# A change to a kernel

A Trainium2 kernel in raw Bass. Each change is traced through the code before it is run; then its result is given, and at the end why.

## The inputs

From the reference program:

~~~python
D_MODEL = 2048
BATCH = 1
SEQ = 256
DEPTH = 1
CHUNK = 64
N_BRANCH = 4
BRANCH_WIDTH = D_MODEL // 2
POOL_WIDTH = BRANCH_WIDTH
POOL_WINDOWS = (2, 4, 8, 16)
POOL_GROUP = POOL_WIDTH // len(POOL_WINDOWS)
SSD_INNER = BRANCH_WIDTH
SSD_HEADDIM = 64
SSD_HEADS = SSD_INNER // SSD_HEADDIM
SSD_STATE = 128
SSD_GROUPS = 4
SSD_HPG = SSD_HEADS // SSD_GROUPS
SSD_CONV = 4
SSD_CONV_DIM = SSD_INNER + 2 * SSD_GROUPS * SSD_STATE
SSD_NORM_GROUPS = SSD_GROUPS
HGRN_KDIM = 128
HGRN_HEADS = BRANCH_WIDTH // HGRN_KDIM
HGRN_VDIM = BRANCH_WIDTH // HGRN_HEADS
HGRN_KEY_WIDTH = HGRN_HEADS * HGRN_KDIM
HGRN_VAL_WIDTH = HGRN_HEADS * HGRN_VDIM
MEM_TOKENS = 256
MEM_HEADS = 4
MEM_WIDTH = BRANCH_WIDTH
MEM_HEAD_DIM = MEM_WIDTH // MEM_HEADS
IN_SPLITS = (POOL_WIDTH, SSD_INNER, SSD_CONV_DIM, SSD_HEADS,
             HGRN_KEY_WIDTH, HGRN_KEY_WIDTH, HGRN_VAL_WIDTH, HGRN_VAL_WIDTH,
             MEM_WIDTH, N_BRANCH * D_MODEL)
IN_COLS = sum(IN_SPLITS)
N_EXPERTS = 64
~~~

The reference program's inputs, by name, type and shape:

~~~text
x: float32 [1, 256, 2048]
mem: float32 [1, 256, 2048]
w_in: float32 [1, 2048, 17424]
conv_w: float32 [1, 4, 2048]
conv_b: float32 [1, 2048]
dt_bias: float32 [1, 16]
a_log: float32 [1, 16]
d_skip: float32 [1, 16]
ssd_norm: float32 [1, 1024]
pool_w: float32 [1, 4, 256, 256]
pool_scale: float32 [1, 1024]
hgrn_lb: float32 [1, 1024]
hgrn_norm: float32 [1, 128]
w_mem_kv: float32 [1, 2048, 2048]
w_branch: float32 [1, 4, 1024, 2048]
w_o: float32 [1, 2048, 2048]
ln1_g: float32 [1, 2048]
ln1_b: float32 [1, 2048]
w_router: float32 [1, 2048, 64]
router_bias: float32 [1, 64]
w_exp_gate: float32 [1, 64, 2048, 256]
w_exp_up: float32 [1, 64, 2048, 256]
w_exp_down: float32 [1, 64, 256, 2048]
w_sh_gate: float32 [1, 2048, 256]
w_sh_up: float32 [1, 2048, 256]
w_sh_down: float32 [1, 256, 2048]
ln2_g: float32 [1, 2048]
ln2_b: float32 [1, 2048]
~~~

## The kernel

This version passes the check below. Parts that the changes do not touch are left out, as marked.

~~~python
import concourse.bass as bass
from concourse import mybir
from concourse.alu_op_type import AluOpType as ALU
f32 = mybir.dt.float32
f32r = mybir.dt.float32r
i32 = mybir.dt.int32
u8 = mybir.dt.uint8
ACT = mybir.ActivationFunctionType
AX = mybir.AxisListType
P = 128
D = 2048
S = 256
TT = S // P
KT = D // P
PARTS = 4
UK, UC = 8, 256
HALVES = 9
QMEM, POOL, FGT, QRY, XS, BC, OGATE, VAL, ZG = range(HALVES)
UP = 2 * HALVES
DBLK = D // UC
UM = 12
N_X = 4
N_KV = 16
# ... lines 24 to 27 left out
N_D0 = N_S0 + 4
N_UNITS = N_D0 + 2
START = 1
RAW, SPLIT = 3, 2
E = 64
TOPK, GROUPS, TOPG = 8, 8, 4
PAIRS = E // 2
CAP = 64
ROUTED_SCALE = 2.5
MASK_SCORE = -1e4
FE = 256
ALPHA = 2.0 ** 0.25
EPS = 1e-5
LEVELS = 9
NP = 28
def build_trunk(nc, units, params, hnorm, wdt, dtb, alog, poolm, poolw, xtok, lnp, wrt, rbias, wgu, wd, out):
    base = 16512
    def at(name, kb, shape, dt=f32):
        return nc.alloc_sbuf_tensor_at(name, shape, dt, offset=base + int(kb * 1024))
# ... lines 47 to 51 left out
    ident = at("ident", 88, [P, P])
    later = at("later", 88.5, [P, P])
    upto = at("upto", 89, [P, P])
    before = at("before", 89.5, [P, P])
# ... lines 56 to 113 left out
    N_CONST = 14
# ... lines 115 to 121 left out
    htok = at("h", 144, [P, TT, D])
    lng = [at("ln1_gain", 96, [P, D]), at("ln2_gain", 64, [P, D])]
    lnb = [at("ln1_bias", 104, [P, D]), at("ln2_bias", 72, [P, D])]
    bns = at("bns", 204, [P, TT, 4, 6])
# ... lines 126 to 137 left out
    EE = [P, TT, E]
# ... lines 139 to 149 left out
    acc = at("acc", 128, [P, TT, D])
    EP = E + 4
    rank = at("rank", 205.5, [P, TT, EP])
    wgt = at("wgt", 206.25, [P, TT, EP])
    slots = at("slots", 94.75, [P, CAP])
    rounds = at("rounds", 207.25, [P, 1], i32)
    rcnt = at("rcnt", 207.3125, [P, 4])
    wgu_t = [at("wgu0", 0, [P, 4, 4, 2 * FE]), at("wgu1", 160, [P, 4, 4, 2 * FE])]
    wd_t = [at("wd0", 112, [P, 2, D]), at("wd1", 96, [P, 2, D])]
    xg = at("xg", 32, [P, KT, 2 * CAP])
    yehi = at("ye_hi", 40, [P, D], f32r)
    yelo = at("ye_lo", 48, [P, D], f32r)
    pick = at("pick", 56, [P, TT, 2, CAP])
    pickw = at("pickw", 57, [P, TT, 2, CAP])
    pickT = at("pickT", 58, [P, TT, P], f32r)
    pickwT = at("pickwT", 62, [P, TT * P])
    wslot = at("wslot", 63, [P, 1])
    eth = at("eth", 59, [P, FE])
    eact = at("eact", 60, [P, FE])
    eactT = at("eactT", 61, [P, 2, P])
    bank = [nc.alloc_psum_tensor(f"bank{b}", [P, 512], f32) for b in range(8)]
    def sem(name):
        return nc.alloc_semaphore(name)
    raw_full = [sem(f"raw_full{s}") for s in range(RAW)]
    hi_done, lo_done, unit_used = sem("hi_done"), sem("lo_done"), sem("unit_used")
# ... lines 175 to 177 left out
    NH = 8
# ... lines 179 to 209 left out
    og = {n: sem("out_" + n) for n in
         "x_in res_ok ln_in stats_ok sd_ok nrm_ok scaled_ok tr_ps hi_ok lo_ok ln_ch w_in whi_ok wlo_ok".split()}
    rt = {n: sem("router_" + n) for n in "ps sum_ok lg_ps exp_ok sel_ok rk_ps ch rounds_ok ready".split()}
    sh = {n: sem("shared_" + n) for n in "th_ok a_ok hi_ok lo_ok acc_ok ch dps".split()}
    ex = {n: sem("expert_" + n) for n in
         "gu_free wslot_ok y_split pick_ok pickw_ok ga_ps xg_act xg_dve gu_ps th_ok a_ok ch at_ps at_ok pt_ps pt_ok y_ps y_ok "
         "sc_ps acc_ok zero round_end out_ok g2".split()}
    gu_full = [sem(f"expert_gu_full{c}") for c in range(4)]
    d_full = [sem(f"expert_d_full{c}") for c in range(2)]
    VC = 35
# ... lines 220 to 225 left out
    def _(sp):
        for u in range(RAW):
            sp.dma_start(raw[u][:, :], units[u]).then_inc(raw_full[u], 16)
        sp.dma_start(wdt_raw[:, :], wdt).then_inc(dt_in, 16)
        sp.dma_start(par[:, :, :], params).then_inc(par_in, 16)
        sp.dma_start(hnw[:, 0:1], hnorm).then_inc(par_in, 16)
        sp.dma_start(dtbias[:, :], dtb).then_inc(par_in, 16)
        sp.dma_start(aneg[:, :], alog).then_inc(par_in, 16)
        with sp.Fori(1, N_UNITS // RAW) as r:
            for u in range(RAW):
                sp.wait_ge(hi_done, r * RAW + (u + 1 - RAW))
                sp.wait_ge(lo_done, r * RAW + (u + 1 - RAW))
                sp.dma_start(raw[u][:, :], units[r * RAW + u]).then_inc(raw_full[u], 16)
        def load_down(pair):
            for c in range(2):
                for j in range(2):
                    sp.dma_start(wd_t[j][:, c, :], wd[pair * 2 + j, c]).then_inc(d_full[c], 16)
        def load_pair(it, pair):
            for c in range(4):
                for j in range(2):
                    sp.wait_ge(ex["gu_free"], it * 4 + (c - 3) + START)
                    sp.dma_start(wgu_t[j][:, c, :, :], wgu[pair * 2 + j, c]).then_inc(gu_full[c], 16)
            sp.wait_ge(ex["y_ps"], it * 4 + START)
            load_down(pair)
        sp.wait_ge(sh["dps"], 8)
        sp.wait_ge(rt["rounds_ok"], 1)
        load_down(0)
        with sp.Fori(1, PAIRS) as pair:
            load_pair(pair, pair)
        n_rounds = sp.value_load(rounds[0:1, 0:1], min_val=1, max_val=4)
        with sp.If(n_rounds > 1):
            with sp.Fori(1, n_rounds) as b:
                with sp.Fori(0, PAIRS) as pair:
                    load_pair(b * PAIRS + pair, pair)
        for t in range(TT):
            for c in range(2):
                sp.wait_ge(og["scaled_ok"], 4 * TT + t * 4 + c * 2 + 2)
                sl = slice(c * 1024, (c + 1) * 1024)
                sp.dma_start(out[t * P:(t + 1) * P, sl], acc[:, t, sl]).then_inc(ex["out_ok"], 16)
        sp.wait_ge(ex["out_ok"], 32 * TT)
    started = [s[n] for n in "cv_ok cx_ps dec_ps dp_ps gs_ok kk_ok o_ps oss_ps p_ok pt_ps sc_ps vh_ok x_ok x_ps y1_ok "
                             "y_ps yh_ok yp_ps ys_ok yss_ps".split()]
# ... lines 268 to 270 left out
    def _(pool):
# ... lines 272 to 321 left out
        for t in range(TT):
            pool.dma_start(htok[:, t, :], xtok[t * P:(t + 1) * P, :]).then_inc(og["x_in"], 16)
        pool.dma_start(wrt_raw[:, :, :], wrt).then_inc(og["w_in"], 16)
        pool.dma_start(lng[0][:, :], lnp[0].partition_broadcast(P)).then_inc(og["ln_in"], 16)
        pool.dma_start(lnb[0][:, :], lnp[1].partition_broadcast(P)).then_inc(og["ln_in"], 16)
        pool.wait_ge(unit_used, N_UNITS - N_X)
        pool.dma_start(lng[1][:, :], lnp[2].partition_broadcast(P)).then_inc(ex["g2"], 16)
        pool.dma_start(lnb[1][:, :], lnp[3].partition_broadcast(P)).then_inc(ex["g2"], 16)
    @block.tensor
    def _(pe):
        pe.wait_ge(lo_done, N_X)
        pe.wait_ge(const_ok, N_CONST)
        pe.wait_ge(dt_w, 2)
# ... lines 335 to 592 left out
        pe.wait_ge(rt["rounds_ok"], 1)
        pe.wait_ge(sh["acc_ok"], 8)
        n_rounds = pe.value_load(rounds[0:1, 0:1], min_val=1, max_val=4)
        with pe.Fori(0, n_rounds) as b:
            def gather(g):
                pe.wait_ge(ex["pick_ok"], b * (PAIRS + 2) + (g + 1))
                for k4 in range(4):
                    pe.wait_ge(ex[("xg_act", "xg_dve")[k4 % 2]], b * (2 * PAIRS + 2) + (g * 2 + k4 // 2) + START)
                    for k in range(4):
                        for t in range(TT):
                            mi = nc.tensor.matmul(bank[k4 % 2][:, k * P:(k + 1) * P],
                                                  htok[:, t, (4 * k4 + k) * P:(4 * k4 + k + 1) * P],
                                                  pick[:, t, :, :].rearrange("p j s -> p (j s)"),
                                                  start=t == 0, stop=t == TT - 1)
                    mi.then_inc(ex["ga_ps"], 1)
            def scatter(i):
                for t in range(TT):
                    for c in range(4):
                        pe.wait_ge(ex["acc_ok"], b * (8 * PAIRS + 8) + i * 8 + max(0, 4 * t + c - 1) + START)
                        for j, y in enumerate((yehi, yelo)):
                            mi = nc.tensor.matmul(bank[6 + c % 2][:, :], pickT[:, t, :], y[:, c * 512:(c + 1) * 512],
                                                  start=j == 0, stop=j == 1)
                        mi.then_inc(ex["sc_ps"], 1)
            gather(0)
            with pe.Fori(0, PAIRS) as pair:
                it = b * PAIRS + pair
                pe.wait_ge(ex["xg_act"], b * (2 * PAIRS + 2) + (pair * 2 + 2) + START)
                pe.wait_ge(ex["xg_dve"], b * (2 * PAIRS + 2) + (pair * 2 + 2) + START)
                pe.wait_ge(ex["a_ok"], it + START)
                for c in range(4):
                    pe.wait_ge(gu_full[c], it * 32 + 32)
                    for k in range(4):
                        for j in range(2):
                            mi = nc.tensor.matmul(bank[3][CAP * j:CAP * j + CAP, :], xg[:, 4 * c + k, CAP * j:CAP * j + CAP],
                                                  wgu_t[j][:, c, k, :], start=c == 0 and k == 0, stop=c == 3 and k == 3)
                    mi.then_inc(ex["gu_free"], 1)
                gather(pair + 1)
                pe.wait_ge(ex["a_ok"], it + 1 + START)
                pe.wait_ge(ex["pt_ok"], it + START)
                for f in range(2):
                    mi = nc.tensor.transpose(bank[2][:, f * P:(f + 1) * P], eact[:, f * P:(f + 1) * P], ident[:, :])
                mi.then_inc(ex["at_ps"], 1)
                pe.wait_ge(ex["zero"], b * 3 + 3)
                pe.wait_ge(ex["y_split"], it * 4 + START)
                scatter(pair)
                pe.wait_ge(ex["pickw_ok"], it + 1)
                pe.wait_ge(ex["at_ok"], it + 1)
                for t in range(TT):
                    mi = nc.tensor.transpose(bank[2][:, S + t * P:S + (t + 1) * P],
                                             pickw[:, t, :, :].rearrange("p j s -> p (j s)"), ident[:, :])
                mi.then_inc(ex["pt_ps"], 1)
                for c in range(4):
                    pe.wait_ge(ex["y_split"], it * 4 + max(0, c - 1) + START)
                    for f in range(2):
                        pe.wait_ge(d_full[f], it * 32 + 32)
                        for j in range(2):
                            mi = nc.tensor.matmul(bank[4 + c % 2][CAP * j:CAP * j + CAP, :], eactT[:, f, CAP * j:CAP * j + CAP],
                                                  wd_t[j][:, f, c * 512:(c + 1) * 512], start=f == 0, stop=f == 1)
                    mi.then_inc(ex["y_ps"], 1)
            pe.wait_ge(ex["y_split"], b * (4 * PAIRS) + 4 * PAIRS + START)
            pe.wait_ge(ex["pt_ok"], b * PAIRS + PAIRS + START)
            scatter(PAIRS)
    @block.scalar
    def _(act):
# ... lines 657 to 663 left out
        def hi(n, u, count):
            act.wait_ge(raw_full[u % RAW], count)
            act.wait_ge(unit_used, n - N_X - SPLIT + 1)
            nc.scalar.activation(whi[u % SPLIT][:, :], raw[u % RAW][:, :], ACT.Copy).then_inc(hi_done, 1)
# ... lines 668 to 806 left out
        def norm_part(k):
            act.wait_ge(og["stats_ok"], k + 1)
            nc.scalar.activation(bnr[:, :, 1:2], bnr[:, :, 0:1], ACT.Sqrt).then_inc(og["sd_ok"], 1)
# ... lines 810 to 812 left out
        for k2 in range(KT // 2):
            act.wait_ge(og["tr_ps"], k2 + 1)
            nc.scalar.activation(hhi[:, 2 * k2:2 * k2 + 2, :], bank[3 + k2 % 4][:, :].rearrange("p (k t) -> p k t", k=2),
                                 ACT.Copy).then_inc(og["hi_ok"], 1)
        for n in (N_S0, N_S0 + 1):
            hi(n, n, (n // RAW + 1) * 16)
        act.wait_ge(rt["ps"], 1)
        nc.scalar.activation(rsum[:, :], bank[7][:, 0:S], ACT.Copy).then_inc(rt["sum_ok"], 1)
        for n in (N_S0 + 2, N_S0 + 3):
            hi(n, n, (n // RAW + 1) * 16)
        act.wait_ge(rt["lg_ps"], 1)
        nc.scalar.activation(score[:, :, :], bank[7][:, S:S + TT * E].rearrange("p (t e) -> p t e", t=TT), ACT.Exp,
                             scale=-1.0).then_inc(rt["exp_ok"], 1)
        hi(N_D0, N_D0, (N_D0 // RAW + 1) * 16)
        act.wait_ge(unit_used, N_D0 - 2 - N_X)
        nc.scalar.activation(sth[:, :], bank[0][:, :], ACT.Tanh, scale=0.5).then_inc(sh["th_ok"], 1)
        hi(N_D0 + 1, N_D0 + 1, ((N_D0 + 1) // RAW + 1) * 16)
        act.wait_ge(sh["a_ok"], 1)
        nc.scalar.activation(shi[:, :, :], sact[:, :].rearrange("p (c t) -> p c t", c=2), ACT.Copy).then_inc(sh["hi_ok"], 1)
        act.wait_ge(rt["rounds_ok"], 1)
        n_rounds = act.value_load(rounds[0:1, 0:1], min_val=1, max_val=4)
        with act.Fori(0, n_rounds) as b:
            def gathered(g, gu):
                act.wait_ge(ex["gu_free"], gu * 4 + START)
                for k4 in (0, 2):
                    act.wait_ge(ex["ga_ps"], b * (4 * PAIRS + 4) + (g * 4 + k4 + 1) + START)
                    nc.scalar.activation(xg[:, 4 * k4:4 * k4 + 4, :], bank[0][:, :].rearrange("p (k s) -> p k s", k=4),
                                         ACT.Copy).then_inc(ex["xg_act"], 1)
            gathered(0, b * PAIRS)
            with act.Fori(0, PAIRS) as pair:
                it = b * PAIRS + pair
                act.wait_ge(ex["gu_free"], it * 4 + 4 + START)
                nc.scalar.activation(eth[:, :], bank[3][:, 0:FE], ACT.Tanh, scale=0.5).then_inc(ex["th_ok"], 1)
                gathered(pair + 1, it + 1)
                act.wait_ge(ex["at_ps"], it + 1 + START)
                act.wait_ge(ex["y_ps"], it * 4 + START)
                nc.scalar.activation(eactT[:, :, :], bank[2][:, 0:S].rearrange("p (f s) -> p f s", f=2), ACT.Copy)\
                    .then_inc(ex["at_ok"], 1)
                act.wait_ge(ex["pt_ps"], it + 1 + START)
                act.wait_ge(ex["y_split"], it * 4 + START)
                nc.scalar.activation(pickwT[:, :], bank[2][:, S:2 * S], ACT.Copy, accum_out=wslot[:, :])\
                    .then_inc(ex["wslot_ok"], 1)
                act.wait_ge(ex["wslot_ok"], it + 1)
                act.wait_ge(ex["sc_ps"], b * (8 * PAIRS + 8) + (pair * 8 + 8))
                for c in range(4):
                    act.wait_ge(ex["y_ps"], it * 4 + (c + 1) + START)
                    nc.scalar.activation(yehi[:, c * 512:(c + 1) * 512], bank[4 + c % 2][:, :], ACT.Copy,
                                         scale=wslot[:, :]).then_inc(ex["y_ok"], 1)
        norm_part(1)
    @block.vector
    def _(dve):
        V = nc.vector
# ... lines 865 to 1126 left out
        def residual(cnt_used, cols, k):
            dve.wait_ge(unit_used, cnt_used)
            hs = htok[:, :, cols]
            V.scalar_tensor_tensor(hs, hs, ALPHA, bank[k % 3][:, :].rearrange("p (t c) -> p t c", t=TT), ALU.mult,
                                   ALU.add).then_inc(og["res_ok"], 1)
# ... lines 1132 to 1140 left out
        def lstep(ins):
            lch[0] += 1
            ins.then_inc(rt["ch"], 1)
            dve.wait_ge(rt["ch"], lch[0])
        def chunk_stats(src, c):
            for t in range(TT):
                lstep(V.bn_stats(bns[:, t, c, :], src[:, t, c * 512:(c + 1) * 512]))
        def norm_stats(k):
            for t in range(TT):
                lstep(V.bn_aggr(bna[:, t, :], bns[:, t, :, :]))
            V.tensor_scalar(bnr[:, :, 0:1], bna[:, :, 1:2], EPS, None, ALU.add).then_inc(og["stats_ok"], 1)
            dve.wait_ge(og["sd_ok"], k + 1)
            lstep(V.reciprocal(bnr[:, :, 2:3], bnr[:, :, 1:2]))
        def norm_scale(k, t, sl):
            v = (htok, acc)[k][:, t, sl]
            lstep(V.scalar_tensor_tensor(v, v, bna[:, t, 0:1], lng[k][:, sl], ALU.subtract, ALU.mult))
            V.scalar_tensor_tensor(v, v, bnr[:, t, 2:3], lnb[k][:, sl], ALU.mult, ALU.add).then_inc(og["scaled_ok"], 1)
        dve.wait_ge(og["res_ok"], 6 + START)
        for c in range(3):
            chunk_stats(htok, c)
# ... lines 1161 to 1167 left out
        chunk_stats(htok, 3)
        norm_stats(0)
        dve.wait_ge(og["ln_in"], 32)
        def h_low(k2):
            dve.wait_ge(og["hi_ok"], k2 + 1)
            sl = slice(2 * k2, 2 * k2 + 2)
            V.tensor_tensor(hlo[:, sl, :], bank[3 + k2 % 4][:, :].rearrange("p (k t) -> p k t", k=2),
                            hhi[:, sl, :].bitcast(f32), ALU.subtract).then_inc(og["lo_ok"], 1)
# ... lines 1176 to 1199 left out
        V.scalar_tensor_tensor(sact[:, :], sact[:, :], 0.5, bank[1][:, :], ALU.mult, ALU.mult).then_inc(sh["a_ok"], 1)
# ... lines 1201 to 1223 left out
        def acc_start(chunks):
            for i in chunks:
                j, t, cc = i // 4, i // 2 % 2, i % 2
                dve.wait_ge(sh["dps"], i + 1)
                sl = slice(j * 1024 + cc * 512, j * 1024 + (cc + 1) * 512)
                V.scalar_tensor_tensor(acc[:, t, sl], htok[:, t, sl], ALPHA, bank[2 + i % 5][:, :], ALU.mult, ALU.add)\
                    .then_inc(sh["acc_ok"], 1)
# ... lines 1231 to 1251 left out
        dve.wait_ge(rt["rounds_ok"], 1)
        dve.wait_ge(unit_used, N_UNITS - N_X)
        n_rounds = dve.value_load(rounds[0:1, 0:1], min_val=1, max_val=4)
        with dve.Fori(0, n_rounds) as b:
            PK = PAIRS + 2
            def choose(g):
                r = rank[:, :, bass.ds(g * 2, 2)].unsqueeze(3).broadcast_to([P, TT, 2, CAP])
                sl = slots[:, :].unsqueeze(1).unsqueeze(1).broadcast_to([P, TT, 2, CAP])
                V.tensor_tensor(pick[:, :, :, :], sl, r, ALU.is_equal).then_inc(ex["pick_ok"], 1)
            def gathered(g, used):
                dve.wait_ge(ex["gu_free"], used * 4 + START)
                for k4 in (1, 3):
                    dve.wait_ge(ex["ga_ps"], b * (4 * PAIRS + 4) + (g * 4 + k4 + 1) + START)
                    V.tensor_copy(xg[:, 4 * k4:4 * k4 + 4, :], bank[1][:, :].rearrange("p (k s) -> p k s", k=4))\
                        .then_inc(ex["xg_dve"], 1)
            def add_out(i):
                for t in range(TT):
                    for c in range(4):
                        dve.wait_ge(ex["sc_ps"], b * (8 * PAIRS + 8) + (i * 8 + 4 * t + c + 1))
                        a = acc[:, t, c * 512:(c + 1) * 512]
                        V.tensor_tensor(a, a, bank[6 + c % 2][:, :], ALU.add).then_inc(ex["acc_ok"], 1)
            dve.wait_ge(ex["ga_ps"], b * (4 * PAIRS + 4) + START)
            choose(0)
            gathered(0, b * PAIRS)
            choose(1)
            V.memset(yehi[:, :].bitcast(f32), 0.0).then_inc(ex["zero"], 1)
            V.memset(yelo[:, :].bitcast(f32), 0.0).then_inc(ex["zero"], 1)
            V.memset(pickT[:, :, :].bitcast(f32), 0.0).then_inc(ex["zero"], 1)
            with dve.Fori(0, PAIRS) as pair:
                it = b * PAIRS + pair
                dve.wait_ge(ex["th_ok"], it + 1)
                dve.wait_ge(ex["at_ps"], it + START)
                V.scalar_tensor_tensor(eact[:, :], eth[:, :], 1.0, bank[3][:, 0:FE], ALU.add, ALU.mult).then_inc(ex["ch"], 1)
                dve.wait_ge(ex["ch"], it + 1)
                V.scalar_tensor_tensor(eact[:, :], eact[:, :], 0.5, bank[3][:, FE:2 * FE], ALU.mult, ALU.mult)\
                    .then_inc(ex["a_ok"], 1)
                dve.wait_ge(ex["pt_ps"], it + START)
                r = rank[:, :, bass.ds(pair * 2, 2)].unsqueeze(3).broadcast_to([P, TT, 2, CAP])
                sl = slots[:, :].unsqueeze(1).unsqueeze(1).broadcast_to([P, TT, 2, CAP])
                V.tensor_tensor(pickw[:, :, :, :], sl, r, ALU.is_equal).then_inc(ex["round_end"], 1)
                dve.wait_ge(ex["round_end"], b * (PAIRS + 1) + (pair + 1))
                V.tensor_tensor(pickw[:, :, :, :], pickw[:, :, :, :],
                                wgt[:, :, bass.ds(pair * 2, 2)].unsqueeze(3).broadcast_to([P, TT, 2, CAP]), ALU.mult)\
                    .then_inc(ex["pickw_ok"], 1)
                gathered(pair + 1, it + 1)
                choose(pair + 2)
                dve.wait_ge(ex["acc_ok"], b * (8 * PAIRS + 8) + pair * 8 + START)
                add_out(pair)
                dve.wait_ge(ex["wslot_ok"], it + 1)
                V.tensor_scalar(pickT[:, :, :], bank[2][:, S:2 * S].rearrange("p (t s) -> p t s", t=TT), 0.0, None,
                                ALU.is_gt).then_inc(ex["pt_ok"], 1)
                for c in range(4):
                    dve.wait_ge(ex["y_ok"], it * 4 + (c + 1) + START)
                    sl = slice(c * 512, (c + 1) * 512)
                    V.scalar_tensor_tensor(yelo[:, sl], bank[4 + c % 2][:, :], wslot[:, :], yehi[:, sl].bitcast(f32),
                                           ALU.mult, ALU.subtract).then_inc(ex["y_split"], 1)
            dve.wait_ge(ex["acc_ok"], b * (8 * PAIRS + 8) + 8 * PAIRS + START)
            add_out(PAIRS)
            dve.wait_ge(ex["pick_ok"], b * PK + PK)
            dve.wait_ge(ex["pickw_ok"], b * PAIRS + PAIRS)
            dve.wait_ge(ex["sc_ps"], b * (8 * PAIRS + 8) + (8 * PAIRS + 8))
            V.tensor_scalar(rank[:, :, :], rank[:, :, :], float(CAP), None, ALU.subtract).then_inc(ex["round_end"], 1)
            dve.wait_ge(ex["round_end"], b * (PAIRS + 1) + (PAIRS + 1))
            dve.wait_ge(ex["acc_ok"], b * (8 * PAIRS + 8) + (8 * PAIRS + 8) + START)
        dve.wait_ge(ex["g2"], 32)
        for c in range(4):
            chunk_stats(acc, c)
# ... lines 1319 to 1323 left out
def _unit(w):
    return w.reshape(UK, P, UC).transpose(1, 0, 2).reshape(P, UK * UC)
def _columns(w):
    return [_unit(w[k:k + UK * P]) for k in range(0, w.shape[0], UK * P)]
def kernel(**inputs):
# ... lines 1329 to 1333 left out
    W = PARTS * UC
# ... lines 1335 to 1377 left out
    arrays = {
# ... lines 1379 to 1382 left out
        "dtb": np.broadcast_to(np.tile(v["dt_bias"][0], TT), (P, TT * 16)),
        "alog": np.broadcast_to(np.tile(v["a_log"][0], TT), (P, TT * 16)),
# ... lines 1385 to 1395 left out
    handles = [nc.dram_tensor(k, a.shape, mybir.dt.from_np(a.dtype), kind="ExternalInput").ap() for k, a in arrays.items()]
    out = nc.dram_tensor("out", (S, D), f32, kind="ExternalOutput").ap()
# ... lines 1398 to 1401 left out
~~~

## The check

Each version is built for the chip and then run in the instruction-level simulator with its race detector on. The run must end, and the outputs must be finite and agree with the reference within bounds. A version can fail by a data race, a semaphore race, a deadlock, NaN or inf, wrong values, a read of memory that it has not written, or a refusal by the build. The simulator fills memory that was never written with NaN and refuses most reads of bytes that still belong to an earlier tile. The race detector takes semaphore waits and drains, with what follows from them, as order. Queue order serves between TensorE's matmuls and transposes, except in the row-tile case below; on another engine it does not order a compute instruction's write after an earlier compute instruction's read, whatever the distance. It also counts as data races, when nothing orders them, two engines on one PSUM bank and 32-partition quadrant, reads included; two matmuls from different row tiles of one tiling mode into one bank and quadrant; and two Pool instructions in which different Q7 cores both read or both write the same 16 partitions, the cores being counted from each operand's start partition. A wait on an engine's compute instruction covers its earlier compute instructions. Most reads of SBUF or PSUM bytes last written under another tensor's name are refused, padding included.

## Change 1, to the kernel above

~~~diff
--- before.py
+++ after.py
@@ -40,6 +40,8 @@
 EPS = 1e-5
 LEVELS = 9
 NP = 28
+QUADS = PAIRS // 2
+Q4 = 4 * CAP
 def build_trunk(nc, units, params, hnorm, wdt, dtb, alog, poolm, poolw, xtok, lnp, wrt, rbias, wgu, wd, out):
     base = 16512
     def at(name, kb, shape, dt=f32):
@@ -120,8 +122,8 @@
     macc = at("macc", 200, [P, 2 * S])
     mtmp = at("mtmp", 202, [P, 2 * S])
     htok = at("h", 144, [P, TT, D])
-    lng = [at("ln1_gain", 96, [P, D]), at("ln2_gain", 64, [P, D])]
-    lnb = [at("ln1_bias", 104, [P, D]), at("ln2_bias", 72, [P, D])]
+    lng = [at("ln1_gain", 96, [P, D]), at("ln2_gain", 0, [P, D])]
+    lnb = [at("ln1_bias", 104, [P, D]), at("ln2_bias", 8, [P, D])]
     bns = at("bns", 204, [P, TT, 4, 6])
     bna = at("bna", 204.25, [P, TT, 2])
     bnr = at("bnr", 204.5, [P, TT, 4])
@@ -147,8 +149,10 @@
     wsum = at("wsum", 111.5, [P, TT, 2])
     rbias_t = at("router_bias", 95.25, [P, E])
     glt = at("group_before", 95, [P, GROUPS, GROUPS])
-    acc = at("acc", 128, [P, TT, D])
-    EP = E + 4
+    acc = [at("acc0", 32, [P, D]), at("acc1", 192, [P, D])]
+    tok_hi = at("h_tok_hi", 128, [P, TT, D], f32r)
+    tok_lo = at("h_tok_lo", 144, [P, TT, D], f32r)
+    EP = E + 8
     rank = at("rank", 205.5, [P, TT, EP])
     wgt = at("wgt", 206.25, [P, TT, EP])
     slots = at("slots", 94.75, [P, CAP])
@@ -156,17 +160,17 @@
     rcnt = at("rcnt", 207.3125, [P, 4])
     wgu_t = [at("wgu0", 0, [P, 4, 4, 2 * FE]), at("wgu1", 160, [P, 4, 4, 2 * FE])]
     wd_t = [at("wd0", 112, [P, 2, D]), at("wd1", 96, [P, 2, D])]
-    xg = at("xg", 32, [P, KT, 2 * CAP])
-    yehi = at("ye_hi", 40, [P, D], f32r)
-    yelo = at("ye_lo", 48, [P, D], f32r)
-    pick = at("pick", 56, [P, TT, 2, CAP])
-    pickw = at("pickw", 57, [P, TT, 2, CAP])
-    pickT = at("pickT", 58, [P, TT, P], f32r)
-    pickwT = at("pickwT", 62, [P, TT * P])
-    wslot = at("wslot", 63, [P, 1])
-    eth = at("eth", 59, [P, FE])
-    eact = at("eact", 60, [P, FE])
-    eactT = at("eactT", 61, [P, 2, P])
+    xg = [at(f"xg{j}", 40 + 16 * j, [P, KT, Q4]) for j in range(2)]
+    yehi = at("ye_hi", 72, [P, D], f32r)
+    yelo = at("ye_lo", 80, [P, D], f32r)
+    pick = at("pick", 200, [P, TT, 4, CAP], f32r)
+    pickw = at("pickw", 202, [P, TT, 2, CAP])
+    pickT = at("pickT", 203, [P, TT, P], f32r)
+    eth = at("eth", 90.5, [P, FE])
+    eact = at("eact", 91.5, [P, FE])
+    eactT = at("eactT", 92.5, [P, 2, P])
+    pickwT = at("pickwT", 93.5, [P, TT * P])
+    wslot = at("wslot", 207.5, [P, 1])
     bank = [nc.alloc_psum_tensor(f"bank{b}", [P, 512], f32) for b in range(8)]
     def sem(name):
         return nc.alloc_semaphore(name)
@@ -210,6 +214,7 @@
     og = {n: sem("out_" + n) for n in
          "x_in res_ok ln_in stats_ok sd_ok nrm_ok scaled_ok tr_ps hi_ok lo_ok ln_ch w_in whi_ok wlo_ok".split()}
     rt = {n: sem("router_" + n) for n in "ps sum_ok lg_ps exp_ok sel_ok rk_ps ch rounds_ok ready".split()}
+    tk = {n: sem("tokens_" + n) for n in "alpha_ok hi_ok lo_ok".split()}
     sh = {n: sem("shared_" + n) for n in "th_ok a_ok hi_ok lo_ok acc_ok ch dps".split()}
     ex = {n: sem("expert_" + n) for n in
          "gu_free wslot_ok y_split pick_ok pickw_ok ga_ps xg_act xg_dve gu_ps th_ok a_ok ch at_ps at_ok pt_ps pt_ok y_ps y_ok "
@@ -257,11 +262,14 @@
             with sp.Fori(1, n_rounds) as b:
                 with sp.Fori(0, PAIRS) as pair:
                     load_pair(b * PAIRS + pair, pair)
+        sp.wait_ge(ex["gu_free"], n_rounds * (4 * PAIRS) + START)
+        sp.dma_start(lng[1][:, :], lnp[2].partition_broadcast(P)).then_inc(ex["g2"], 16)
+        sp.dma_start(lnb[1][:, :], lnp[3].partition_broadcast(P)).then_inc(ex["g2"], 16)
         for t in range(TT):
             for c in range(2):
                 sp.wait_ge(og["scaled_ok"], 4 * TT + t * 4 + c * 2 + 2)
                 sl = slice(c * 1024, (c + 1) * 1024)
-                sp.dma_start(out[t * P:(t + 1) * P, sl], acc[:, t, sl]).then_inc(ex["out_ok"], 16)
+                sp.dma_start(out[t * P:(t + 1) * P, sl], acc[t][:, sl]).then_inc(ex["out_ok"], 16)
         sp.wait_ge(ex["out_ok"], 32 * TT)
     started = [s[n] for n in "cv_ok cx_ps dec_ps dp_ps gs_ok kk_ok o_ps oss_ps p_ok pt_ps sc_ps vh_ok x_ok x_ps y1_ok "
                              "y_ps yh_ok yp_ps ys_ok yss_ps".split()]
@@ -324,9 +332,11 @@
         pool.dma_start(wrt_raw[:, :, :], wrt).then_inc(og["w_in"], 16)
         pool.dma_start(lng[0][:, :], lnp[0].partition_broadcast(P)).then_inc(og["ln_in"], 16)
         pool.dma_start(lnb[0][:, :], lnp[1].partition_broadcast(P)).then_inc(og["ln_in"], 16)
-        pool.wait_ge(unit_used, N_UNITS - N_X)
-        pool.dma_start(lng[1][:, :], lnp[2].partition_broadcast(P)).then_inc(ex["g2"], 16)
-        pool.dma_start(lnb[1][:, :], lnp[3].partition_broadcast(P)).then_inc(ex["g2"], 16)
+        for t in range(TT):
+            pool.wait_ge(tk["alpha_ok"], TT)
+            pool.wait_ge(tk["hi_ok"], t + 1)
+            nc.gpsimd.tensor_tensor(tok_lo[:, t, :], htok[:, t, :], tok_hi[:, t, :].bitcast(f32), ALU.subtract)\
+                .then_inc(tk["lo_ok"], 1)
     @block.tensor
     def _(pe):
         pe.wait_ge(lo_done, N_X)
@@ -594,64 +604,79 @@
         pe.wait_ge(sh["acc_ok"], 8)
         n_rounds = pe.value_load(rounds[0:1, 0:1], min_val=1, max_val=4)
         with pe.Fori(0, n_rounds) as b:
-            def gather(g):
-                pe.wait_ge(ex["pick_ok"], b * (PAIRS + 2) + (g + 1))
-                for k4 in range(4):
-                    pe.wait_ge(ex[("xg_act", "xg_dve")[k4 % 2]], b * (2 * PAIRS + 2) + (g * 2 + k4 // 2) + START)
-                    for k in range(4):
-                        for t in range(TT):
-                            mi = nc.tensor.matmul(bank[k4 % 2][:, k * P:(k + 1) * P],
-                                                  htok[:, t, (4 * k4 + k) * P:(4 * k4 + k + 1) * P],
-                                                  pick[:, t, :, :].rearrange("p j s -> p (j s)"),
-                                                  start=t == 0, stop=t == TT - 1)
-                    mi.then_inc(ex["ga_ps"], 1)
-            def scatter(i):
-                for t in range(TT):
+            pe.wait_ge(tk["lo_ok"], TT)
+            def gather_block(i, j, before):
+                pe.wait_ge(ex[("xg_act", "xg_dve")[j % 2]], b * (2 * PAIRS + 4) + before + START)
+                for k in range(2):
+                    o = bank[j % 2][:, k * Q4:(k + 1) * Q4]
+                    sl = slice((2 * i + k) * P, (2 * i + k + 1) * P)
+                    for t in range(TT):
+                        for x, h in enumerate((tok_hi, tok_lo)):
+                            mi = nc.tensor.matmul(o, h[:, t, sl], pick[:, t, :, :].rearrange("p j s -> p (j s)"),
+                                                  start=t == 0 and x == 0, stop=t == TT - 1 and x == 1)
+                mi.then_inc(ex["ga_ps"], 1)
+            def scatter(i, chunks):
+                for j in chunks:
+                    t, c = j // 4, j % 4
+                    pe.wait_ge(ex["acc_ok"], b * (8 * PAIRS + 8) + i * 8 + max(0, j - 1) + START)
+                    for x, y in enumerate((yehi, yelo)):
+                        mi = nc.tensor.matmul(bank[6 + c % 2][:, :], pickT[:, t, :], y[:, c * 512:(c + 1) * 512],
+                                              start=x == 0, stop=x == 1)
+                    mi.then_inc(ex["sc_ps"], 1)
+            pe.wait_ge(ex["pick_ok"], b * (QUADS + 2) + 1)
+            for j in range(8):
+                gather_block(j, j, j // 2)
+            with pe.Fori(0, PAIRS // 4) as four:
+                for u in range(4):
+                    pair = four * 4 + u
+                    it = b * PAIRS + pair
+                    buf, half = xg[u // 2], u % 2
+                    if half == 0:
+                        pe.wait_ge(ex["xg_act"], b * (2 * PAIRS + 4) + (pair * 2 + 4) + START)
+                        pe.wait_ge(ex["xg_dve"], b * (2 * PAIRS + 4) + (pair * 2 + 4) + START)
+                        pe.wait_ge(ex["pick_ok"], b * (QUADS + 2) + (four * 2 + (u // 2 + 2)))
+                    pe.wait_ge(ex["a_ok"], it + START)
                     for c in range(4):
-                        pe.wait_ge(ex["acc_ok"], b * (8 * PAIRS + 8) + i * 8 + max(0, 4 * t + c - 1) + START)
-                        for j, y in enumerate((yehi, yelo)):
-                            mi = nc.tensor.matmul(bank[6 + c % 2][:, :], pickT[:, t, :], y[:, c * 512:(c + 1) * 512],
-                                                  start=j == 0, stop=j == 1)
-                        mi.then_inc(ex["sc_ps"], 1)
-            gather(0)
-            with pe.Fori(0, PAIRS) as pair:
-                it = b * PAIRS + pair
-                pe.wait_ge(ex["xg_act"], b * (2 * PAIRS + 2) + (pair * 2 + 2) + START)
-                pe.wait_ge(ex["xg_dve"], b * (2 * PAIRS + 2) + (pair * 2 + 2) + START)
-                pe.wait_ge(ex["a_ok"], it + START)
-                for c in range(4):
-                    pe.wait_ge(gu_full[c], it * 32 + 32)
-                    for k in range(4):
-                        for j in range(2):
-                            mi = nc.tensor.matmul(bank[3][CAP * j:CAP * j + CAP, :], xg[:, 4 * c + k, CAP * j:CAP * j + CAP],
-                                                  wgu_t[j][:, c, k, :], start=c == 0 and k == 0, stop=c == 3 and k == 3)
-                    mi.then_inc(ex["gu_free"], 1)
-                gather(pair + 1)
-                pe.wait_ge(ex["a_ok"], it + 1 + START)
-                pe.wait_ge(ex["pt_ok"], it + START)
-                for f in range(2):
-                    mi = nc.tensor.transpose(bank[2][:, f * P:(f + 1) * P], eact[:, f * P:(f + 1) * P], ident[:, :])
-                mi.then_inc(ex["at_ps"], 1)
-                pe.wait_ge(ex["zero"], b * 3 + 3)
-                pe.wait_ge(ex["y_split"], it * 4 + START)
-                scatter(pair)
-                pe.wait_ge(ex["pickw_ok"], it + 1)
-                pe.wait_ge(ex["at_ok"], it + 1)
-                for t in range(TT):
-                    mi = nc.tensor.transpose(bank[2][:, S + t * P:S + (t + 1) * P],
-                                             pickw[:, t, :, :].rearrange("p j s -> p (j s)"), ident[:, :])
-                mi.then_inc(ex["pt_ps"], 1)
-                for c in range(4):
-                    pe.wait_ge(ex["y_split"], it * 4 + max(0, c - 1) + START)
+                        pe.wait_ge(gu_full[c], it * 32 + 32)
+                        for k in range(4):
+                            for j in range(2):
+                                mi = nc.tensor.matmul(bank[3][CAP * j:CAP * j + CAP, :],
+                                                      buf[:, 4 * c + k, CAP * (2 * half + j):CAP * (2 * half + j + 1)],
+                                                      wgu_t[j][:, c, k, :], start=c == 0 and k == 0, stop=c == 3 and k == 3)
+                        mi.then_inc(ex["gu_free"], 1)
+                    pe.wait_ge(ex["zero"], b * 3 + 3)
+                    pe.wait_ge(ex["y_split"], it * 4 + START)
+                    pe.wait_ge(ex["pt_ok"], it + START)
+                    for j in range(3):
+                        gather_block(4 * half + j, j, pair * 2 + (4 + j // 2))
+                        scatter(pair, (2 * j, 2 * j + 1))
+                    pe.wait_ge(ex["a_ok"], it + 1 + START)
                     for f in range(2):
-                        pe.wait_ge(d_full[f], it * 32 + 32)
-                        for j in range(2):
-                            mi = nc.tensor.matmul(bank[4 + c % 2][CAP * j:CAP * j + CAP, :], eactT[:, f, CAP * j:CAP * j + CAP],
-                                                  wd_t[j][:, f, c * 512:(c + 1) * 512], start=f == 0, stop=f == 1)
-                    mi.then_inc(ex["y_ps"], 1)
+                        mi = nc.tensor.transpose(bank[2][:, f * P:(f + 1) * P], eact[:, f * P:(f + 1) * P], ident[:, :])
+                    mi.then_inc(ex["at_ps"], 1)
+                    pe.wait_ge(ex["pickw_ok"], b * (PAIRS + 1) + (pair + 1))
+                    for t in range(TT):
+                        mi = nc.tensor.transpose(bank[2][:, S + t * P:S + (t + 1) * P],
+                                                 pickw[:, t, :, :].rearrange("p j s -> p (j s)"), ident[:, :])
+                    mi.then_inc(ex["pt_ps"], 1)
+                    gather_block(4 * half + 3, 3, pair * 2 + 5)
+                    scatter(pair, (6, 7))
+                    pe.wait_ge(ex["at_ok"], it + 1)
+                    for c in range(4):
+                        if c == 2:
+                            pe.wait_ge(ex["xg_act"], b * (2 * PAIRS + 4) + (pair * 2 + 6) + START)
+                        if c == 3:
+                            pe.wait_ge(ex["xg_dve"], b * (2 * PAIRS + 4) + (pair * 2 + 6) + START)
+                        for f in range(2):
+                            pe.wait_ge(d_full[f], it * 32 + 32)
+                            for j in range(2):
+                                mi = nc.tensor.matmul(bank[(4, 5, 0, 1)[c]][CAP * j:CAP * j + CAP, :],
+                                                      eactT[:, f, CAP * j:CAP * j + CAP],
+                                                      wd_t[j][:, f, c * 512:(c + 1) * 512], start=f == 0, stop=f == 1)
+                        mi.then_inc(ex["y_ps"], 1)
             pe.wait_ge(ex["y_split"], b * (4 * PAIRS) + 4 * PAIRS + START)
             pe.wait_ge(ex["pt_ok"], b * PAIRS + PAIRS + START)
-            scatter(PAIRS)
+            scatter(PAIRS, range(8))
     @block.scalar
     def _(act):
         for n in range(N_X):
@@ -818,6 +843,8 @@
             hi(n, n, (n // RAW + 1) * 16)
         act.wait_ge(rt["ps"], 1)
         nc.scalar.activation(rsum[:, :], bank[7][:, 0:S], ACT.Copy).then_inc(rt["sum_ok"], 1)
+        act.wait_ge(og["scaled_ok"], 4 * TT)
+        nc.scalar.activation(acc[1][:, :], htok[:, 1, :], ACT.Copy, scale=ALPHA).then_inc(tk["alpha_ok"], 1)
         for n in (N_S0 + 2, N_S0 + 3):
             hi(n, n, (n // RAW + 1) * 16)
         act.wait_ge(rt["lg_ps"], 1)
@@ -826,38 +853,46 @@
         hi(N_D0, N_D0, (N_D0 // RAW + 1) * 16)
         act.wait_ge(unit_used, N_D0 - 2 - N_X)
         nc.scalar.activation(sth[:, :], bank[0][:, :], ACT.Tanh, scale=0.5).then_inc(sh["th_ok"], 1)
+        act.wait_ge(lo_done, N_D0)
+        nc.scalar.activation(acc[0][:, :], htok[:, 0, :], ACT.Copy, scale=ALPHA).then_inc(tk["alpha_ok"], 1)
         hi(N_D0 + 1, N_D0 + 1, ((N_D0 + 1) // RAW + 1) * 16)
         act.wait_ge(sh["a_ok"], 1)
         nc.scalar.activation(shi[:, :, :], sact[:, :].rearrange("p (c t) -> p c t", c=2), ACT.Copy).then_inc(sh["hi_ok"], 1)
+        act.wait_ge(unit_used, N_D0 - N_X)
+        for t in range(TT):
+            nc.scalar.activation(tok_hi[:, t, :], htok[:, t, :], ACT.Copy).then_inc(tk["hi_ok"], 1)
         act.wait_ge(rt["rounds_ok"], 1)
         n_rounds = act.value_load(rounds[0:1, 0:1], min_val=1, max_val=4)
         with act.Fori(0, n_rounds) as b:
-            def gathered(g, gu):
-                act.wait_ge(ex["gu_free"], gu * 4 + START)
-                for k4 in (0, 2):
-                    act.wait_ge(ex["ga_ps"], b * (4 * PAIRS + 4) + (g * 4 + k4 + 1) + START)
-                    nc.scalar.activation(xg[:, 4 * k4:4 * k4 + 4, :], bank[0][:, :].rearrange("p (k s) -> p k s", k=4),
-                                         ACT.Copy).then_inc(ex["xg_act"], 1)
-            gathered(0, b * PAIRS)
-            with act.Fori(0, PAIRS) as pair:
-                it = b * PAIRS + pair
-                act.wait_ge(ex["gu_free"], it * 4 + 4 + START)
-                nc.scalar.activation(eth[:, :], bank[3][:, 0:FE], ACT.Tanh, scale=0.5).then_inc(ex["th_ok"], 1)
-                gathered(pair + 1, it + 1)
-                act.wait_ge(ex["at_ps"], it + 1 + START)
-                act.wait_ge(ex["y_ps"], it * 4 + START)
-                nc.scalar.activation(eactT[:, :, :], bank[2][:, 0:S].rearrange("p (f s) -> p f s", f=2), ACT.Copy)\
-                    .then_inc(ex["at_ok"], 1)
-                act.wait_ge(ex["pt_ps"], it + 1 + START)
-                act.wait_ge(ex["y_split"], it * 4 + START)
-                nc.scalar.activation(pickwT[:, :], bank[2][:, S:2 * S], ACT.Copy, accum_out=wslot[:, :])\
-                    .then_inc(ex["wslot_ok"], 1)
-                act.wait_ge(ex["wslot_ok"], it + 1)
-                act.wait_ge(ex["sc_ps"], b * (8 * PAIRS + 8) + (pair * 8 + 8))
-                for c in range(4):
-                    act.wait_ge(ex["y_ps"], it * 4 + (c + 1) + START)
-                    nc.scalar.activation(yehi[:, c * 512:(c + 1) * 512], bank[4 + c % 2][:, :], ACT.Copy,
-                                         scale=wslot[:, :]).then_inc(ex["y_ok"], 1)
+            def gathered(buf, i, before):
+                act.wait_ge(ex["ga_ps"], b * (4 * PAIRS + 8) + before + 1 + START)
+                nc.scalar.activation(xg[buf][:, 2 * i:2 * i + 2, :], bank[0][:, :].rearrange("p (k s) -> p k s", k=2),
+                                     ACT.Copy).then_inc(ex["xg_act"], 1)
+            for j in range(0, 8, 2):
+                gathered(0, j, j)
+            with act.Fori(0, PAIRS // 4) as four:
+                for u in range(4):
+                    pair = four * 4 + u
+                    it = b * PAIRS + pair
+                    buf, half = 1 - u // 2, u % 2
+                    act.wait_ge(ex["gu_free"], it * 4 + 4 + START)
+                    nc.scalar.activation(eth[:, :], bank[3][:, 0:FE], ACT.Tanh, scale=0.5).then_inc(ex["th_ok"], 1)
+                    for j in (0, 2):
+                        gathered(buf, 4 * half + j, pair * 4 + (8 + j))
+                    act.wait_ge(ex["at_ps"], it + 1 + START)
+                    act.wait_ge(ex["y_ps"], it * 4 + START)
+                    nc.scalar.activation(eactT[:, :, :], bank[2][:, 0:S].rearrange("p (f s) -> p f s", f=2), ACT.Copy)\
+                        .then_inc(ex["at_ok"], 1)
+                    act.wait_ge(ex["pt_ps"], it + 1 + START)
+                    act.wait_ge(ex["y_split"], it * 4 + START)
+                    nc.scalar.activation(pickwT[:, :], bank[2][:, S:2 * S], ACT.Copy, accum_out=wslot[:, :])\
+                        .then_inc(ex["wslot_ok"], 1)
+                    act.wait_ge(ex["wslot_ok"], it + 1)
+                    act.wait_ge(ex["sc_ps"], b * (8 * PAIRS + 8) + (pair * 8 + 8))
+                    for c in range(4):
+                        act.wait_ge(ex["y_ps"], it * 4 + (c + 1) + START)
+                        nc.scalar.activation(yehi[:, c * 512:(c + 1) * 512], bank[(4, 5, 0, 1)[c]][:, :], ACT.Copy,
+                                             scale=wslot[:, :]).then_inc(ex["y_ok"], 1)
         norm_part(1)
     @block.vector
     def _(dve):
@@ -1144,7 +1179,7 @@
             dve.wait_ge(rt["ch"], lch[0])
         def chunk_stats(src, c):
             for t in range(TT):
-                lstep(V.bn_stats(bns[:, t, c, :], src[:, t, c * 512:(c + 1) * 512]))
+                lstep(V.bn_stats(bns[:, t, c, :], src[t][:, c * 512:(c + 1) * 512]))
         def norm_stats(k):
             for t in range(TT):
                 lstep(V.bn_aggr(bna[:, t, :], bns[:, t, :, :]))
@@ -1152,12 +1187,12 @@
             dve.wait_ge(og["sd_ok"], k + 1)
             lstep(V.reciprocal(bnr[:, :, 2:3], bnr[:, :, 1:2]))
         def norm_scale(k, t, sl):
-            v = (htok, acc)[k][:, t, sl]
+            v = (htok[:, t, :], acc[t])[k][:, sl]
             lstep(V.scalar_tensor_tensor(v, v, bna[:, t, 0:1], lng[k][:, sl], ALU.subtract, ALU.mult))
             V.scalar_tensor_tensor(v, v, bnr[:, t, 2:3], lnb[k][:, sl], ALU.mult, ALU.add).then_inc(og["scaled_ok"], 1)
         dve.wait_ge(og["res_ok"], 6 + START)
         for c in range(3):
-            chunk_stats(htok, c)
+            chunk_stats([htok[:, t, :] for t in range(TT)], c)
         dve.wait_ge(og["whi_ok"], 1)
         V.tensor_tensor(wrt_st[:, :, E:2 * E], wrt_raw[:, :, :], wrt_st[:, :, 0:E].bitcast(f32), ALU.subtract)\
             .then_inc(og["wlo_ok"], 1)
@@ -1165,7 +1200,7 @@
         for k in range(6, 8):
             residual(N_O0 + 2 * k + 2 - N_X, slice(k * UC, (k + 1) * UC), k)
         dve.wait_ge(og["res_ok"], DBLK + START)
-        chunk_stats(htok, 3)
+        chunk_stats([htok[:, t, :] for t in range(TT)], 3)
         norm_stats(0)
         dve.wait_ge(og["ln_in"], 32)
         def h_low(k2):
@@ -1226,8 +1261,8 @@
                 j, t, cc = i // 4, i // 2 % 2, i % 2
                 dve.wait_ge(sh["dps"], i + 1)
                 sl = slice(j * 1024 + cc * 512, j * 1024 + (cc + 1) * 512)
-                V.scalar_tensor_tensor(acc[:, t, sl], htok[:, t, sl], ALPHA, bank[2 + i % 5][:, :], ALU.mult, ALU.add)\
-                    .then_inc(sh["acc_ok"], 1)
+                dve.wait_ge(tk["alpha_ok"], TT)
+                V.tensor_tensor(acc[t][:, sl], acc[t][:, sl], bank[2 + i % 5][:, :], ALU.add).then_inc(sh["acc_ok"], 1)
         dve.wait_ge(rt["ps"], 1)
         acc_start(range(4))
         dve.wait_ge(rt["sel_ok"], 1)
@@ -1253,65 +1288,72 @@
         dve.wait_ge(unit_used, N_UNITS - N_X)
         n_rounds = dve.value_load(rounds[0:1, 0:1], min_val=1, max_val=4)
         with dve.Fori(0, n_rounds) as b:
-            PK = PAIRS + 2
             def choose(g):
+                r = rank[:, :, bass.ds(g * 4, 4)].unsqueeze(3).broadcast_to([P, TT, 4, CAP])
+                sl = slots[:, :].unsqueeze(1).unsqueeze(1).broadcast_to([P, TT, 4, CAP])
+                V.tensor_tensor(pick[:, :, :, :], sl, r, ALU.is_equal).then_inc(ex["pick_ok"], 1)
+            def weigh(g):
                 r = rank[:, :, bass.ds(g * 2, 2)].unsqueeze(3).broadcast_to([P, TT, 2, CAP])
+                w = wgt[:, :, bass.ds(g * 2, 2)].unsqueeze(3).broadcast_to([P, TT, 2, CAP])
                 sl = slots[:, :].unsqueeze(1).unsqueeze(1).broadcast_to([P, TT, 2, CAP])
-                V.tensor_tensor(pick[:, :, :, :], sl, r, ALU.is_equal).then_inc(ex["pick_ok"], 1)
-            def gathered(g, used):
-                dve.wait_ge(ex["gu_free"], used * 4 + START)
-                for k4 in (1, 3):
-                    dve.wait_ge(ex["ga_ps"], b * (4 * PAIRS + 4) + (g * 4 + k4 + 1) + START)
-                    V.tensor_copy(xg[:, 4 * k4:4 * k4 + 4, :], bank[1][:, :].rearrange("p (k s) -> p k s", k=4))\
-                        .then_inc(ex["xg_dve"], 1)
-            def add_out(i):
-                for t in range(TT):
-                    for c in range(4):
-                        dve.wait_ge(ex["sc_ps"], b * (8 * PAIRS + 8) + (i * 8 + 4 * t + c + 1))
-                        a = acc[:, t, c * 512:(c + 1) * 512]
-                        V.tensor_tensor(a, a, bank[6 + c % 2][:, :], ALU.add).then_inc(ex["acc_ok"], 1)
-            dve.wait_ge(ex["ga_ps"], b * (4 * PAIRS + 4) + START)
+                V.tensor_tensor(pickw[:, :, :, :], sl, r, ALU.is_equal).then_inc(ex["round_end"], 1)
+                dve.wait_ge(ex["round_end"], b * (PAIRS + 2) + (g + 1))
+                V.tensor_tensor(pickw[:, :, :, :], pickw[:, :, :, :], w, ALU.mult).then_inc(ex["pickw_ok"], 1)
+            def gathered(buf, i, before):
+                dve.wait_ge(ex["ga_ps"], b * (4 * PAIRS + 8) + before + 1 + START)
+                V.tensor_copy(xg[buf][:, 2 * i:2 * i + 2, :], bank[1][:, :].rearrange("p (k s) -> p k s", k=2))\
+                    .then_inc(ex["xg_dve"], 1)
+            def add_out(i, chunks):
+                for j in chunks:
+                    t, c = j // 4, j % 4
+                    dve.wait_ge(ex["sc_ps"], b * (8 * PAIRS + 8) + (i * 8 + j + 1))
+                    a = acc[t][:, c * 512:(c + 1) * 512]
+                    V.tensor_tensor(a, a, bank[6 + c % 2][:, :], ALU.add).then_inc(ex["acc_ok"], 1)
+            dve.wait_ge(ex["ga_ps"], b * (4 * PAIRS + 8) + START)
             choose(0)
-            gathered(0, b * PAIRS)
-            choose(1)
+            dve.wait_ge(ex["pt_ps"], b * PAIRS + START)
+            weigh(0)
             V.memset(yehi[:, :].bitcast(f32), 0.0).then_inc(ex["zero"], 1)
             V.memset(yelo[:, :].bitcast(f32), 0.0).then_inc(ex["zero"], 1)
             V.memset(pickT[:, :, :].bitcast(f32), 0.0).then_inc(ex["zero"], 1)
-            with dve.Fori(0, PAIRS) as pair:
-                it = b * PAIRS + pair
-                dve.wait_ge(ex["th_ok"], it + 1)
-                dve.wait_ge(ex["at_ps"], it + START)
-                V.scalar_tensor_tensor(eact[:, :], eth[:, :], 1.0, bank[3][:, 0:FE], ALU.add, ALU.mult).then_inc(ex["ch"], 1)
-                dve.wait_ge(ex["ch"], it + 1)
-                V.scalar_tensor_tensor(eact[:, :], eact[:, :], 0.5, bank[3][:, FE:2 * FE], ALU.mult, ALU.mult)\
-                    .then_inc(ex["a_ok"], 1)
-                dve.wait_ge(ex["pt_ps"], it + START)
-                r = rank[:, :, bass.ds(pair * 2, 2)].unsqueeze(3).broadcast_to([P, TT, 2, CAP])
-                sl = slots[:, :].unsqueeze(1).unsqueeze(1).broadcast_to([P, TT, 2, CAP])
-                V.tensor_tensor(pickw[:, :, :, :], sl, r, ALU.is_equal).then_inc(ex["round_end"], 1)
-                dve.wait_ge(ex["round_end"], b * (PAIRS + 1) + (pair + 1))
-                V.tensor_tensor(pickw[:, :, :, :], pickw[:, :, :, :],
-                                wgt[:, :, bass.ds(pair * 2, 2)].unsqueeze(3).broadcast_to([P, TT, 2, CAP]), ALU.mult)\
-                    .then_inc(ex["pickw_ok"], 1)
-                gathered(pair + 1, it + 1)
-                choose(pair + 2)
-                dve.wait_ge(ex["acc_ok"], b * (8 * PAIRS + 8) + pair * 8 + START)
-                add_out(pair)
-                dve.wait_ge(ex["wslot_ok"], it + 1)
-                V.tensor_scalar(pickT[:, :, :], bank[2][:, S:2 * S].rearrange("p (t s) -> p t s", t=TT), 0.0, None,
-                                ALU.is_gt).then_inc(ex["pt_ok"], 1)
-                for c in range(4):
-                    dve.wait_ge(ex["y_ok"], it * 4 + (c + 1) + START)
-                    sl = slice(c * 512, (c + 1) * 512)
-                    V.scalar_tensor_tensor(yelo[:, sl], bank[4 + c % 2][:, :], wslot[:, :], yehi[:, sl].bitcast(f32),
-                                           ALU.mult, ALU.subtract).then_inc(ex["y_split"], 1)
+            for j in range(1, 8, 2):
+                gathered(0, j, j)
+            choose(1)
+            with dve.Fori(0, PAIRS // 4) as four:
+                for u in range(4):
+                    pair = four * 4 + u
+                    it = b * PAIRS + pair
+                    buf, half = 1 - u // 2, u % 2
+                    dve.wait_ge(ex["th_ok"], it + 1)
+                    dve.wait_ge(ex["at_ps"], it + START)
+                    V.scalar_tensor_tensor(eact[:, :], eth[:, :], 1.0, bank[3][:, 0:FE], ALU.add, ALU.mult)\
+                        .then_inc(ex["ch"], 1)
+                    dve.wait_ge(ex["ch"], it + 1)
+                    V.scalar_tensor_tensor(eact[:, :], eact[:, :], 0.5, bank[3][:, FE:2 * FE], ALU.mult, ALU.mult)\
+                        .then_inc(ex["a_ok"], 1)
+                    dve.wait_ge(ex["acc_ok"], b * (8 * PAIRS + 8) + pair * 8 + START)
+                    add_out(pair, (0, 1))
+                    gathered(buf, 4 * half + 1, pair * 4 + 9)
+                    add_out(pair, (2, 3, 4, 5))
+                    gathered(buf, 4 * half + 3, pair * 4 + 11)
+                    add_out(pair, (6, 7))
+                    dve.wait_ge(ex["wslot_ok"], it + 1)
+                    V.tensor_scalar(pickT[:, :, :], bank[2][:, S:2 * S].rearrange("p (t s) -> p t s", t=TT), 0.0, None,
+                                    ALU.is_gt).then_inc(ex["pt_ok"], 1)
+                    for c in range(4):
+                        dve.wait_ge(ex["y_ok"], it * 4 + (c + 1) + START)
+                        sl = slice(c * 512, (c + 1) * 512)
+                        V.scalar_tensor_tensor(yelo[:, sl], bank[(4, 5, 0, 1)[c]][:, :], wslot[:, :],
+                                               yehi[:, sl].bitcast(f32), ALU.mult, ALU.subtract).then_inc(ex["y_split"], 1)
+                    weigh(pair + 1)
+                    if half == 1:
+                        choose(four * 2 + (u // 2 + 2))
             dve.wait_ge(ex["acc_ok"], b * (8 * PAIRS + 8) + 8 * PAIRS + START)
-            add_out(PAIRS)
-            dve.wait_ge(ex["pick_ok"], b * PK + PK)
-            dve.wait_ge(ex["pickw_ok"], b * PAIRS + PAIRS)
-            dve.wait_ge(ex["sc_ps"], b * (8 * PAIRS + 8) + (8 * PAIRS + 8))
+            add_out(PAIRS, range(8))
+            dve.wait_ge(ex["pick_ok"], b * (QUADS + 2) + (QUADS + 2))
+            dve.wait_ge(ex["pickw_ok"], b * (PAIRS + 1) + (PAIRS + 1))
             V.tensor_scalar(rank[:, :, :], rank[:, :, :], float(CAP), None, ALU.subtract).then_inc(ex["round_end"], 1)
-            dve.wait_ge(ex["round_end"], b * (PAIRS + 1) + (PAIRS + 1))
+            dve.wait_ge(ex["round_end"], b * (PAIRS + 2) + (PAIRS + 2))
             dve.wait_ge(ex["acc_ok"], b * (8 * PAIRS + 8) + (8 * PAIRS + 8) + START)
         dve.wait_ge(ex["g2"], 32)
         for c in range(4):
~~~

### Trace

1. The diff, in order.
- Constants: `QUADS` = 16, `Q4` = 256.
- ln2 gain and bias move to 0 and 8 KB. `acc` becomes `acc0` at 32 and `acc1` at 192.
- New `tok_hi` at 128 and `tok_lo` at 144. `EP` becomes 72. `xg` becomes two 16 KB buffers at 40 and 56. The expert tiles are re-placed.
- New semaphores `tk`: `alpha_ok`, `hi_ok`, `lo_ok`.
- SP: the ln2 loads follow a `gu_free` wait, and the output comes from `acc[t]`.
- Pool: the ln2 loads are replaced by a subtract into `tok_lo`.
- PE: gathers work on quads, in blocks on banks 0/1, interleaved with scatter (banks 6/7). The transposes (bank 2) are moved, and the down product uses banks 4, 5, 0, 1.
- ACT: alpha copies, `tok_hi` copies, and new `gathered` and bank list.
- DVE: `acc_start`, `choose`, `weigh`, `gathered`, `add_out`, loop by four, new per-round counts.

2. Map in KB: `wgu0` 0-32, `acc0` 32-40, `xg0` 40-56, `xg1` 56-72, `ye_hi` 72-80, `ye_lo` 80-88, constants from 88, `eth` 90.5, `eact` 91.5, `eactT` 92.5-93.5, `pickwT` 93.5-94.5, `slots` 94.75. Then `wd1` 96-112, `wd0` 112-128, `tok_hi` 128-144, `tok_lo` 144-160 over `h`, `wgu1` 160-192, `acc1` 192-200, `pick` 200-202, `pickw` 202-203, `pickT` 203-204. `rank` takes 2·72·4 = 576 bytes from 205.5 and ends at 206.0625; `wgt` ends at 206.8125; `wslot` is at 207.5. The live expert tiles overlap nowhere.

3. Can Pool overwrite `h` too early? It waits `tk["alpha_ok"], TT` (both ACT scalings done) and `tk["hi_ok"], t + 1`. ACT issued the `tok_hi` copies after `unit_used, N_D0 - N_X`, past the PE transposes of `h`. The DVE writes precede ACT's `scaled_ok, 4 * TT`. `acc_start` no longer reads `htok`. Both Pool inputs are in SBUF. PE waits `tk["lo_ok"], TT`. Closed. What occupied 32 and 192 before is left out (partly lines 47 to 51); `lo_done, N_D0` and `rt["ps"]` guard these writes, and no verdict rests on them.

4. Do ln2 loads land on live weights? `gu_free` rises 4 per pair, 128 per round. SP waits `n_rounds * (4 * PAIRS) + START`, so the last gate matmul has finished. DVE waits `g2` 32, the full count of both DMAs. Closed.

5. Gather counts. `ga_ps` per round is 8 + 4·32 = 136 = `4 * PAIRS + 8`. `xg_act` is 4 + 2·32 = 68, matching. Pair 0: blocks 8 to 11, ACT waits 9 and 11 plus START, DVE waits 10 and 12. Pair 17: ACT waits 77 and 79, DVE 78 and 80. Pair 31: DVE's last wait is 31·4+12 = 136. PE's reuse waits at pair 0 are `xg` 4, 4, 5, 5, the preceding same-bank evacuations. Closed.

6. Is `pick` overwritten while read? `choose(1)` follows DVE's wait for block 8. `choose(2)` comes at u = 1 after DVE's wait for block 16. At u = 2 PE asks for `pick_ok` four·2+3, which is `choose(four·2+2)`. At four = 7 the last is `choose(17)`, columns 68 to 71 of 72. There are 18 per round = `QUADS + 2`. Closed.

7. `xg` buffers: at u = 0 PE reads `xg[0]` and the evacuations fill `xg[1]`. Its last readers are the previous pair's gate matmuls, covered by `gu_free, it * 4 + 4 + START` on ACT and by `th_ok` on DVE. Closed.

8. Banks 0/1 now also carry y chunks 2 and 3. Before c == 2 PE waits `xg_act` at pair·2+6, and before c == 3 `xg_dve` at pair·2+6: exactly the last evacuations (4+2 at pair 0). Before the next pair's gather, PE waits `y_split, it * 4 + START`, so both readers are finished. Closed.

9. `weigh`: 33 calls and one subtract give `round_end` 34 per round, as used. PE waits `pickw_ok` b·33+pair+1. `weigh(pair + 1)` follows `wslot_ok, it + 1`, which ACT raised after `pt_ps`, so the transposes of the old `pickw` are finished. `weigh(32)` reads `wgt` columns 64 and 65, never read before in the printed code. Their writer is in left-out lines, so this stays open and could matter only at pair 31.

10. Bank 2. It holds the eact transposes in columns 0 to 255 and the pickw transposes in 256 to 511. PE now does:
`mi.then_inc(ex["at_ps"], 1)`
`pe.wait_ge(ex["pickw_ok"], b * (PAIRS + 1) + (pair + 1))`
`nc.tensor.transpose(bank[2][:, S + t * P:S + (t + 1) * P], ...)`.
ACT does `act.wait_ge(ex["at_ps"], it + 1 + START)`, then `act.wait_ge(ex["y_ps"], it * 4 + START)`, then reads `bank[2][:, 0:S]` into `eactT` and raises `at_ok`. Is anything ordering that read against the pickw transposes? The removed code had `pe.wait_ge(ex["at_ok"], it + 1)` before them. The new one stands after `pt_ps`, `gather_block(4 * half + 3, ...)` and `scatter(pair, (6, 7))`.

11. Numbers for b = 0, pair 0: `at_ps` reaches 2 and releases ACT, whose `y_ps` wait is 1, already met by START. PE needs `pickw_ok` 1, raised by `weigh(0)` before the loop, so PE goes straight on. Could another wait carry order? PE's most recent waits on ACT or DVE work are `a_ok` 2 (eact written, before `at_ps`) and the `xg_act` reuse waits of blocks 0 to 2, all from before ACT's read. In the other direction ACT learns of the pickw transposes only by `pt_ps`, waited for after the read. No path orders the two.

12. Do different columns save it? The Trainium skill's PSUM page says the collision unit is bank by 32-partition quadrant, disjoint columns included, and a PE write against a ScalarE read raises the error. Both accesses span all 128 partitions of bank 2. The check counts this pair as a data race. Every pair repeats it: at pair 31 PE needs `pickw_ok` 32, already made by `weigh(31)` at the end of pair 30.

13. Other bank 2 pairs: DVE's `pickT` read is before `pt_ok`, which PE awaits as `pt_ok, it + START` before the next transposes. ACT's `pickwT` read precedes `wslot_ok`, which DVE awaits before reading the bank. ACT's `eactT` read is before that on the same engine. These close; only the pair of steps 10 to 12 stays open.

14. Scatter and accumulation: chunk j waits `acc_ok` i·8+max(0, j-1), so banks 6/7 are free. Chunks 0, 1 go after block 0, and DVE takes `add_out` (0, 1) before block 1's evacuation. Block 3 needs `xg_dve` for block 1, which DVE performs after chunks 0 and 1; chunks 2 to 5 need no later block. No cycle appears. The round end drops its `sc_ps` wait, but `add_out` itself waits up to i·8+8. Closed.

15. Ranking: the bank 2 conflict between PE's pickw transposes and ACT's `eactT` read is unordered at the first pair of the first round, on every schedule that a happens-before detector examines. The `wgt` padding is only possible and comes at pair 31. The forecast is a data race on PSUM bank 2.

Verdict before the run: it fails with a data race (chance of passing: 4 in 100).

### Result

The version failed with a data race.

~~~text
PsumBankConflict: PSUM bank conflict (core 0): Activation READ(bank2) and the earlier PE WRITE(bank2) both use PSUM bank 2, partitions 0-31, and nothing orders them: the earlier instruction is PE instruction #10483 and engine Activation is only synchronized with PE instructions through #10481.
Prior Instruction I-4948 :  PE Matmult out=[dt.float32@bank2_set+384:[[512, 128], [1, 128]]] in=[dt.float32@ident_58_set:[[128, 128], [1, 128]], dt.float32@pickw_181_set+128:[[256, 128], [1, 128]]] start_tensor_calc=True stop_tensor_calc=True is_transpose=True tile_size=(128, 128) tile_position=(0, 0)  update:S[expert_pt_ps]++1
Current Instruction I-6238 : ACT Activation wait:S[expert_y_ps]>=R[Activation_tmp_6235] out=[dt.float32@eactT_185_set:[[256, 128], [1, 256]]] in=[dt.float32@bank2_set:[[512, 128], [1, 256]], 0, 1, 0] func=ActivationFunctionType.Copy  update:S[expert_at_ok]++1
~~~

## Trying a fix

Steps 10 to 12 found this fault. PE #10483 is the `pickw` transpose into bank 2, column 384. ACT's I-6238 reads columns 0 to 255 into `eactT`, ordered with PE only through #10481. The `at_ok` wait must precede both `pickw` transposes.

~~~diff
--- before.py
+++ after.py
@@ -656,4 +656,5 @@
                     mi.then_inc(ex["at_ps"], 1)
                     pe.wait_ge(ex["pickw_ok"], b * (PAIRS + 1) + (pair + 1))
+                    pe.wait_ge(ex["at_ok"], it + 1)
                     for t in range(TT):
                         mi = nc.tensor.transpose(bank[2][:, S + t * P:S + (t + 1) * P],
@@ -662,5 +663,4 @@
                     gather_block(4 * half + 3, 3, pair * 2 + 5)
                     scatter(pair, (6, 7))
-                    pe.wait_ge(ex["at_ok"], it + 1)
                     for c in range(4):
                         if c == 2:
~~~

With the wait ahead, ACT's read of bank 2 completes before PE writes the `pickw` transposes, and `eactT` is still ready for the down product. ACT reaches `at_ok` from gather blocks 0 and 2, `at_ps` and the previous pair's `y_ps`, all issued earlier by PE, so no cycle appears and no count changes. The chief risk is a fault that this one hid, above all `weigh(32)` reading `wgt` columns 64 and 65, whose writer is not printed. Chance of passing: 66 in 100.

The patched version passed the check.

The pass confirms the cause: with the wait ahead of both transposes the race is gone, and no second fault appeared, though the patched version was not run on a chip. The patch cures the fault. It gives up the overlap of ACT's copy with `gather_block(4 * half + 3, 3, pair * 2 + 5)` and `scatter(pair, (6, 7))`; placing the wait and the `pickw` transposes behind those two would keep it.

## Why change 1 failed

The check's statement and the Trainium skill's PSUM page decide the case: two engines conflict by bank and 32-partition quadrant, even on disjoint columns. Before the change, `pe.wait_ge(ex["at_ok"], it + 1)` stood ahead of the `pickw` transposes. By that page a TensorE write that overlaps a ScalarE read raises PSUM_COLLISION and can give wrong data, so a run on a chip could go wrong when the two overlap in time.

The trace in hindsight. Steps 10, 11 and 12 decided the case and hold. Step 11's list of PE's waits is inexact: block 1 waits for `xg_dve`, not `xg_act`, and the scatter chunks also wait for `acc_ok`. Those waits too are met by work that does not follow ACT's read, so the conclusion stands.

Recounts agree: 136 `ga_ps`, 68 `xg_act` and 34 `round_end` per round, and `choose(17)` ending at column 71 of 72. Step 9's doubt about `wgt` columns 64 and 65 rested on left-out lines; the patched version keeps `weigh(pair + 1)`, so its pass shows that the check does not object to that read. Step 3 left the earlier users of 32 and 192 KB to left-out lines; the tiles placed there also stand in the patched version.

To carry over. When work is reordered around a PSUM bank that holds two tiles in different columns, check that some wait, direct or through another engine, still orders the other engine's read of the first tile and PE's write of the second wherever they share a quadrant. Disjoint columns of one bank and quadrant give no protection.
